# Expert gate/up projections: split into K halves in the first quad, the up accumulator's PSUM bank, and the third quad's weight loads

A Trainium2 kernel in raw Bass, reviewed for correctness before it was run.

## The reference

~~~python
import jax, jax.numpy as jnp
from jax import lax
import numpy as np
D_MODEL = 1024
BATCH = 1
SEQ = 256
DEPTH = 1
CONV_WIDTH = 512
CONV_KERNEL = 3
N_HEADS = 8
HEAD_DIM = 64
ATTN_WIDTH = N_HEADS * HEAD_DIM
MOBA_BLOCK = 256
MOBA_TOPK = 3
QUERY_CHUNK = 32
N_GROUPS = 4
EXPERTS_PER_GROUP = 8
N_EXPERTS = N_GROUPS * EXPERTS_PER_GROUP
EXPERT_TOPK = 2
D_EXPERT = 256
LN_EPS = 1e-5
IN_COLS = 3 * CONV_WIDTH + 3 * ATTN_WIDTH + 2 * D_MODEL
SPLITS = [CONV_WIDTH, 2 * CONV_WIDTH, 3 * CONV_WIDTH,
          3 * CONV_WIDTH + ATTN_WIDTH, 3 * CONV_WIDTH + 2 * ATTN_WIDTH,
          3 * CONV_WIDTH + 3 * ATTN_WIDTH, 3 * CONV_WIDTH + 3 * ATTN_WIDTH + D_MODEL]
kernel_name = 'hybrid_conv_moba_hmoe'
def layer_norm(x, g, b):
    xf = x.astype(jnp.float32)
    mu = jnp.mean(xf, axis=-1, keepdims=True)
    var = jnp.mean(jnp.square(xf - mu), axis=-1, keepdims=True)
    return ((xf - mu) * lax.rsqrt(var + LN_EPS) * g + b).astype(x.dtype)
def causal_depthwise_conv(u, w):
    return lax.conv_general_dilated(
        u, w[:, None, :].astype(u.dtype), window_strides=(1,),
        padding=[(CONV_KERNEL - 1, 0)], dimension_numbers=('NWC', 'WIO', 'NWC'),
        feature_group_count=u.shape[-1])
def alibi_slopes():
    return jnp.asarray(2.0 ** (-8.0 * np.arange(1, N_HEADS + 1) / N_HEADS), jnp.float32)
def moba_attention(q, k, v, slopes):
    nb_, h_, s_, hd = q.shape
    s_pad = -(-s_ // MOBA_BLOCK) * MOBA_BLOCK
    pad = ((0, 0), (0, 0), (0, s_pad - s_), (0, 0))
    nblk = s_pad // MOBA_BLOCK
    kb = jnp.pad(k, pad).reshape(nb_, h_, nblk, MOBA_BLOCK, hd)
    vb = jnp.pad(v, pad).reshape(nb_, h_, nblk, MOBA_BLOCK, hd)
    kmean = jnp.mean(kb, axis=3)
    topk = min(MOBA_TOPK, nblk)
    n_chunks = s_ // QUERY_CHUNK
    qc = q.reshape(nb_, h_, n_chunks, QUERY_CHUNK, hd).transpose(2, 0, 1, 3, 4)
    scale = HEAD_DIM ** -0.5
    bidx = jnp.arange(nb_)[:, None, None, None]
    hidx = jnp.arange(h_)[None, :, None, None]
    offs = jnp.arange(MOBA_BLOCK)
    blk_ids = jnp.arange(nblk)
    def chunk_step(args):
        ci, qi = args
        t = ci * QUERY_CHUNK + jnp.arange(QUERY_CHUNK)
        own = (ci * QUERY_CHUNK) // MOBA_BLOCK
        gate = jnp.einsum('bhqd,bhnd->bhqn', qi, kmean).astype(jnp.float32)
        gate = jnp.where(blk_ids < own, gate, -jnp.inf)
        _, sel = lax.top_k(gate, topk)
        sel_valid = sel < own
        k_sel = kb[bidx, hidx, sel]
        v_sel = vb[bidx, hidx, sel]
        pos_past = sel[..., None] * MOBA_BLOCK + offs
        s_past = jnp.einsum('bhqd,bhqnkd->bhqnk', qi, k_sel).astype(jnp.float32) * scale
        s_past = s_past - slopes[:, None, None, None] * (t[:, None, None] - pos_past)
        s_past = jnp.where(sel_valid[..., None], s_past, -jnp.inf)
        k_own = lax.dynamic_slice_in_dim(kb, own, 1, axis=2)[:, :, 0]
        v_own = lax.dynamic_slice_in_dim(vb, own, 1, axis=2)[:, :, 0]
        pos_own = own * MOBA_BLOCK + offs
        s_own = jnp.einsum('bhqd,bhkd->bhqk', qi, k_own).astype(jnp.float32) * scale
        s_own = s_own - slopes[:, None, None] * (t[:, None] - pos_own)
        s_own = jnp.where(pos_own <= t[:, None], s_own, -jnp.inf)
        scores = jnp.concatenate(
            [s_past.reshape(nb_, h_, QUERY_CHUNK, topk * MOBA_BLOCK), s_own], axis=-1)
        p = jax.nn.softmax(scores, axis=-1).astype(v.dtype)
        p_past = p[..., :topk * MOBA_BLOCK].reshape(nb_, h_, QUERY_CHUNK, topk, MOBA_BLOCK)
        p_own = p[..., topk * MOBA_BLOCK:]
        return (jnp.einsum('bhqnk,bhqnkd->bhqd', p_past, v_sel)
                + jnp.einsum('bhqk,bhkd->bhqd', p_own, v_own))
    out = lax.map(chunk_step, (jnp.arange(n_chunks), qc))
    return out.transpose(1, 2, 0, 3, 4).reshape(nb_, h_, s_, hd)
def hybrid_mixer(x, w_in, conv_w, w_out_conv, w_out_attn, w_o, slopes):
    nb_, s_, _ = x.shape
    proj = jnp.einsum('bsd,dc->bsc', x, w_in)
    c_b, c_c, c_x, q, k, v, g_a, g_b = jnp.split(proj, SPLITS, axis=-1)
    y_conv = jnp.einsum('bsc,cd->bsd', c_b * causal_depthwise_conv(c_c * c_x, conv_w), w_out_conv)
    heads = lambda z: z.reshape(nb_, s_, N_HEADS, HEAD_DIM).transpose(0, 2, 1, 3)
    o = moba_attention(heads(q), heads(k), heads(v), slopes)
    o = o.transpose(0, 2, 1, 3).reshape(nb_, s_, ATTN_WIDTH)
    y_attn = jnp.einsum('bsc,cd->bsd', o, w_out_attn)
    y = jax.nn.sigmoid(g_a) * y_conv + jax.nn.sigmoid(g_b) * y_attn
    return jnp.einsum('bsd,de->bse', y, w_o)
def hierarchical_moe(x, w_router_group, w_router_expert, w_gate, w_up, w_down):
    nb_, s_, d_ = x.shape
    xt = x.reshape(-1, d_)
    g_prob = jax.nn.softmax((xt @ w_router_group).astype(jnp.float32), axis=-1)
    g_top_p, g_top = lax.top_k(g_prob, 1)
    e_logits = (xt @ w_router_expert).astype(jnp.float32).reshape(-1, N_GROUPS, EXPERTS_PER_GROUP)
    e_in_group = jnp.take_along_axis(e_logits, g_top[:, :, None], axis=1)[:, 0]
    e_top_logit, e_top = lax.top_k(e_in_group, EXPERT_TOPK)
    gate = g_top_p * jax.nn.softmax(e_top_logit, axis=-1)
    expert_id = g_top * EXPERTS_PER_GROUP + e_top
    combine = jnp.sum(jax.nn.one_hot(expert_id, N_EXPERTS, dtype=jnp.float32)
                      * gate[..., None], axis=1)
    h = (jax.nn.silu(jnp.einsum('td,edf->tef', xt, w_gate))
         * jnp.einsum('td,edf->tef', xt, w_up)
         * combine[..., None].astype(x.dtype))
    return jnp.einsum('tef,efd->td', h, w_down).reshape(nb_, s_, d_)
def setup_inputs(seed: int = 0) -> dict:
    key = jax.random.key(seed)
    ks = jax.random.split(key, 16)
    beta = (8.0 * DEPTH) ** -0.25
    nrm = lambda k, shape, sc: jax.random.normal(k, shape, jnp.float32) * sc
    ones = lambda n: jnp.ones((n,), jnp.float32)
    col_scale = jnp.concatenate([
        ones(CONV_WIDTH), ones(CONV_WIDTH), beta * ones(CONV_WIDTH),
        ones(ATTN_WIDTH), ones(ATTN_WIDTH), beta * ones(ATTN_WIDTH), ones(2 * D_MODEL)])
    return {
        'x': nrm(ks[0], (BATCH, SEQ, D_MODEL), 1.0),
        'w_in': nrm(ks[1], (DEPTH, D_MODEL, IN_COLS), D_MODEL ** -0.5) * col_scale,
        'conv_w': nrm(ks[2], (DEPTH, CONV_KERNEL, CONV_WIDTH), CONV_KERNEL ** -0.5),
        'w_out_conv': nrm(ks[3], (DEPTH, CONV_WIDTH, D_MODEL), beta * CONV_WIDTH ** -0.5),
        'w_out_attn': nrm(ks[4], (DEPTH, ATTN_WIDTH, D_MODEL), beta * ATTN_WIDTH ** -0.5),
        'w_o': nrm(ks[5], (DEPTH, D_MODEL, D_MODEL), beta * D_MODEL ** -0.5),
        'ln1_g': 1.0 + nrm(ks[6], (DEPTH, D_MODEL), 0.02),
        'ln1_b': nrm(ks[7], (DEPTH, D_MODEL), 0.02),
        'w_router_group': nrm(ks[8], (DEPTH, D_MODEL, N_GROUPS), D_MODEL ** -0.5),
        'w_router_expert': nrm(ks[9], (DEPTH, D_MODEL, N_EXPERTS), D_MODEL ** -0.5),
        'w_gate': nrm(ks[10], (DEPTH, N_EXPERTS, D_MODEL, D_EXPERT), beta * D_MODEL ** -0.5),
        'w_up': nrm(ks[11], (DEPTH, N_EXPERTS, D_MODEL, D_EXPERT), beta * D_MODEL ** -0.5),
        'w_down': nrm(ks[12], (DEPTH, N_EXPERTS, D_EXPERT, D_MODEL), beta * D_EXPERT ** -0.5),
        'ln2_g': 1.0 + nrm(ks[13], (DEPTH, D_MODEL), 0.02),
        'ln2_b': nrm(ks[14], (DEPTH, D_MODEL), 0.02),
    }
def reference(x, w_in, conv_w, w_out_conv, w_out_attn, w_o, ln1_g, ln1_b,
              w_router_group, w_router_expert, w_gate, w_up, w_down, ln2_g, ln2_b):
    alpha = (2.0 * DEPTH) ** 0.25
    slopes = alibi_slopes()
    for l in range(DEPTH):
        mix = hybrid_mixer(x, w_in[l], conv_w[l], w_out_conv[l], w_out_attn[l], w_o[l], slopes)
        x = layer_norm(alpha * x + mix, ln1_g[l], ln1_b[l])
        ffn = hierarchical_moe(x, w_router_group[l], w_router_expert[l], w_gate[l], w_up[l], w_down[l])
        x = layer_norm(alpha * x + ffn, ln2_g[l], ln2_b[l])
    return x
_drawn_inputs = setup_inputs
def setup_inputs(seed=0):
    import zlib
    import numpy as np
    out = dict(_drawn_inputs(seed))
    spreads = {}
    factors = {'ln1_b': 2.755, 'ln2_g': 7.51, 'ln2_b': 7.873, 'ln1_g': 2.675}
    for name, (base, spread) in spreads.items():
        noise = np.random.default_rng([zlib.crc32(name.encode()), seed]).standard_normal(out[name].shape)
        drawn = base * np.exp(spread * noise) if base else spread * noise
        out[name] = __import__('jax').numpy.asarray(drawn.astype(out[name].dtype))
    for name, factor in factors.items():
        out[name] = (out[name] * factor).astype(out[name].dtype)
    return out
~~~

## The kernel before

This version passed the check below.

Parts that the change does not touch are left out, as marked.

~~~python
import numpy as np
import concourse.bass as bass
from concourse import mybir
from contextlib import ExitStack
F32 = mybir.dt.float32
F32R = mybir.dt.float32r
BF16 = mybir.dt.bfloat16
I32 = mybir.dt.int32
ALU = mybir.AluOpType
ACT = mybir.ActivationFunctionType
AX = mybir.AxisListType
P = 128
SEQ, DM = 256, 1024
TT = SEQ // P
KC = DM // P
CW, AW = 512, 512
CC = CW // P
NH, HD = 8, 64
NG, EPG, DE = 4, 8, 256
NE = NG * EPG
FC = DE // P
QE = 4
NQ = NE // QE
SLOTS = P // QE
NL = NG + NE
EPS = 1e-5
ALPHA = 2.0 ** 0.25
SCALE = HD ** -0.5
MASKED = -1e30
MAX_ROUNDS = NQ + TT * SEQ // SLOTS
N_CONSTS = 11
N_SMALL = 16 * 7
FAR = 1000000
COL_B, COL_C, COL_X, COL_Q, COL_K, COL_V = (CW * i for i in range(6))
COL_GA = 3 * CW + 3 * AW
COL_GB = COL_GA + DM
GRP = 2 * P
NRAW, NSPL = 2, 4
HALF = 512
X1_PARTS = TT
Y_PIECES = ((4, 0, HALF), (5, HALF, HALF + HALF // 2), (6, HALF + HALF // 2, DM))
NY = len(Y_PIECES)
WARM_X, WARM_UNIT, WARM_NORM = 4, 4, 4
WARM_ROUND = 4, 3
WARM_LAST = 2, 4, 6
WARM_ROUTE = 9
KHALF = KC // 2
KPARTS = ((0, 2), (2, KHALF), (KHALF, KC))
XG_BANK = 4, 7, 5
NK = len(KPARTS)
def hybrid_block(nc, x, w_in, conv_w, w_out_conv, w_out_attn, w_o, ln1_g, ln1_b,
                 w_router_group, w_router_expert, w_gate, w_up, w_down, ln2_g, ln2_b, out):
    x_v = x[0, :, :].rearrange("(t p) d -> p t d", p=P)
    out_v = out[0, :, :].rearrange("(t p) d -> p t d", p=P)
    win_v = w_in[0, :, :].rearrange("(p k) c -> p k c", k=KC)
    wc_v = w_out_conv[0, :, :].rearrange("(j p) d -> p j d", p=P)
    wa_v = w_out_attn[0, :, :].rearrange("(j p) d -> p j d", p=P)
    wo_v = w_o[0, :, :].rearrange("(j p) d -> p j d", p=P)
    convw_v = conv_w[0, :, :].rearrange("i (j p) -> p j i", p=P)
    gcol_v = ln1_g[0, :].rearrange("(p k) -> p k", k=KC)
    bcol_v = ln1_b[0, :].rearrange("(p k) -> p k", k=KC)
    wrg_v = w_router_group[0, :, :].rearrange("(p k) g -> p k g", k=KC)
    wre_v = w_router_expert[0, :, :].rearrange("(p k) e -> p k e", k=KC)
    wg_v = w_gate[0, :, :, :].rearrange("e (p k) f -> p e k f", k=KC)
    wu_v = w_up[0, :, :, :].rearrange("e (p k) f -> p e k f", k=KC)
    wd_v = w_down[0, :, :, :].rearrange("e (p j) d -> p e j d", j=FC)
    ctx = ExitStack()
    with ctx:
        def sb(name, shape, dt=F32, where=ctx):
            return where.enter_context(nc.sbuf_tensor(name, shape, dt))
        def sem(name):
            return ctx.enter_context(nc.semaphore(name))
        x1_scope = ExitStack()
        x1 = sb("x1", [P, TT, DM], where=x1_scope)
        x1_scope.close()
        dn_x_scope = ExitStack()
        dn_x = sb("dn_x", [P, FC, DM], where=dn_x_scope)
        dn_x_scope.close()
        x1n = sb("x1n", [P, TT, DM])
        pick = sb("pick", [P, TT, QE, SLOTS])
        rank = sb("rank", [P, TT, NE])
        ident = sb("ident", [P, P])
        gcol = sb("gcol", [P, KC])
        bcol = sb("bcol", [P, KC])
        slot_id = sb("slot_id", [P, SLOTS])
        half_neg = sb("half_neg", [P, TT])
        stats = sb("stats", [P, TT, 2, 6])
# ... lines 88 to 92 left out
        comb = sb("comb", [P, TT, NE])
        gu0 = sb("gu0", [P, QE, 2, KC, DE])
        dn_scope = ExitStack()
        qT = sb("qT", [P, CC, SEQ], where=dn_scope)
# ... lines 97 to 195 left out
        group_key = sb("group_key", [P, NG], where=route_scope)
        round_id = sb("round_id", [P, MAX_ROUNDS + 1], where=route_scope)
        neg_mean = sb("neg_mean", [P, TT], where=route_scope)
        rounds_f = sb("rounds_f", [P, 4, 16], where=route_scope)
        both = sb("both", [P, NL], where=route_scope)
        route_scope.close()
        rt_scope.close()
        offs_scope.close()
        dn_r = sb("dn_r", [P, FC, DM])
        bank = [ctx.enter_context(nc.psum_tensor(f"bank{i}", [P, HALF], F32)) for i in range(8)]
        gu = [gu0, gu1]
        dn_early = [dn_z, dn_o, dn_x, dn_r]
        NE_EARLY = len(dn_early)
        result = gu0[:, 0, 0, :, :].rearrange("p k c -> p (k c)").rearrange("p (t d) -> p t d", t=TT)
        spare = gu0[:, 0, 1, :, :].rearrange("p k c -> p (k c)")
        scaled, less_scaled, centred = (spare[:, i * HALF:(i + 1) * HALF] for i in range(3))
        by_rstd, by_mean = (gu0[:, 1, i, 0, 0:TT * P].rearrange("p (t s) -> p t s", t=TT) for i in range(2))
        e_in, e_out = share[:, 0, :, :], share[:, 1, :, :]
        x_in = [sem(f"x_in{t}") for t in range(TT)]
        first_in = [sem(f"first_in{h}") for h in range(2)]
        first_hi = sem("first_hi")
        first_lo = sem("first_lo")
        small_in = sem("small_in")
        raw_in = [sem(f"raw_in{i}") for i in range(NRAW)]
        ln_in = sem("ln_in")
        gu_in = [sem(f"gu_in{i}") for i in range(2)]
        dn_in = [sem(f"dn_in{i}") for i in range(2)]
        gate2_in = sem("gate2_in")
        dn_early_in = sem("dn_early_in")
        ln_row_done = sem("ln_row_done")
        ln2_in = sem("ln2_in")
        ln2_done = sem("ln2_done")
        dn_cols_in = {i: sem(f"dn_cols_in{i}") for i in range(1, NY)}
        dn_first_rows_in = sem("dn_first_rows_in")
        dn_left_in = [sem(f"dn_left_in{j}") for j in range(FC)]
        last_up_end = sem("last_up_end")
        last_gu_in = [[sem(f"last_gu_in{c}{e}") for e in range(QE)] for c in range(2)]
        out_done = sem("out_done")
        ident_done = sem("ident_done")
        consts = sem("consts")
        pool_link = sem("pool_link")
        xT_ps = sem("xT_ps")
        xh_done = sem("xh_done")
        xl_done = sem("xl_done")
        hi_done = sem("hi_done")
        lo_done = sem("lo_done")
        unit_done = sem("unit_done")
        evac_a = sem("evac_a")
        evac_v = sem("evac_v")
        score_ps = sem("score_ps")
        score_sb = sem("score_sb")
        exp_done = sem("exp_done")
        prob_done = sem("prob_done")
        pT_ps = sem("pT_ps")
        pT_done = sem("pT_done")
# ... lines 251 to 311 left out
        NA = len(phase_a)
        PB = NA + len(lead)
        JP = KC // 2
        START = {"q": COL_Q, "k": COL_K, "v": COL_V, "cc": COL_C, "cx": COL_X, "cb": COL_B,
# ... lines 316 to 319 left out
        UNITS = 2 * len(sequence)
        U0 = 2 * PB
        UPJ = 8
        APART_AT = P // 2
        AHEAD = NSPL - 2
        UA = 12
        LAST_PROBS = UA + 3 * CC
# ... lines 327 to 335 left out
        def _(sp):
            def load_pair(slot, kind, idx, first=False):
                s = raw_in[slot]
                dst = raw[:, slot, :].rearrange("p (k c) -> p k c", k=KC)
                if kind in START:
                    for i, k in enumerate((0, KC // 2)):
                        sp.dma_start(dst[:, k:k + KC // 2, :],
                                     win_v[:, k:k + KC // 2, bass.ds(idx * GRP + START[kind], GRP)]
                                     ).then_inc(first_in[i] if first else s, 16)
                elif kind == "ca":
                    sp.dma_start(dst[:, 0:CC, :], wc_v[:, :, bass.ds(idx * GRP, GRP)]).then_inc(s, 16)
                    sp.dma_start(dst[:, CC:KC, :], wa_v[:, :, bass.ds(idx * GRP, GRP)]).then_inc(s, 16)
                else:
                    for i in range(2):
                        sp.dma_start(dst[:, :, i * P:(i + 1) * P],
                                     wo_v[:, bass.ds(idx * 2 + i, 1), :].rearrange(
                                         "p a (k c) -> p (a k) c", k=KC)).then_inc(s, 16)
            def load_gu(h, q, experts=range(QE), parts=range(2)):
                for c in parts:
                    for e in experts:
                        sp.dma_start(gu[h][:, e, c, :, :],
                                     (wg_v, wu_v)[c][:, bass.ds(q * QE + e, 1), :, :]).then_inc(gu_in[h], 16)
            def load_dn_one(q, e):
                sp.dma_start(dn[:, bass.ds(e, 1), :, :],
# ... lines 360 to 363 left out
            def load_dn_cols(i, q):
                _, lo, hi = Y_PIECES[i]
                if i == 0:
                    for j in range(FC):
                        sp.dma_start(dn[:, :, j, lo:hi],
                                     wd_v[:, q * QE:(q + 1) * QE, j, lo:hi]).then_inc(dn_left_in[j], 16)
                    sp.dma_start(dn[:, :, 0, hi:DM],
                                 wd_v[:, q * QE:(q + 1) * QE, 0, hi:DM]).then_inc(dn_first_rows_in, 16)
                else:
                    sp.dma_start(dn[:, :, 1, lo:hi],
                                 wd_v[:, q * QE:(q + 1) * QE, 1, lo:hi]).then_inc(dn_cols_in[i], 16)
            def load_last_gu(c):
                for e in range(QE):
                    for i in range(2 if c and e == QE - 1 else 1):
                        ks = slice(i * KHALF, (i + 1) * KHALF) if c and e == QE - 1 else slice(0, KC)
                        sp.dma_start(gu[(NQ - 1) % 2][:, e, c, ks, :],
                                     (wg_v, wu_v)[c][:, (NQ - 1) * QE + e, ks, :]
                                     ).then_inc(last_up_end if i else last_gu_in[c][e], 16)
            for t in range(TT):
                sp.dma_start(x1[:, t, :], x_v[:, t, :]).then_inc(x_in[t], 16)
            ahead = [(e, c) for e in range(QE) for c in range(2)]
            for n in range(PB):
                if n >= NRAW:
                    sp.wait_ge(lo_done, 2 * (n - NRAW + 1))
                load_pair(n % NRAW, *sequence[n], first=n == 0)
                if n >= 4 and n not in (7, 10, 14):
                    e, c = ahead.pop(0)
                    sp.dma_start(gu0[:, e, c, :, :], (wg_v, wu_v)[c][:, e, :, :]).then_inc(gu_in[0], 16)
            assert not ahead
            for j in range(JP - 1):
# ... lines 394 to 403 left out
            sp.wait_ge(lo_done, 2 * (n - NRAW + 1))
            load_pair(n % NRAW, *sequence[n])
            def load_dn_early(i, rows=slice(0, FC)):
                sp.dma_start(dn_early[i][:, rows, :], wd_v[:, QE + i, rows, :]).then_inc(dn_early_in, 16)
            sp.wait_ge(unit_done, UNITS - 6)
            load_gu(1, 1, [0])
            sp.wait_ge(lo_done, UNITS - 2)
            load_gu(1, 1, [1], parts=[0])
            sp.wait_ge(unit_done, UNITS - 4)
            load_dn_early(0)
            sp.wait_ge(lo_done, UNITS)
            load_gu(1, 1, [1], parts=[1])
            sp.wait_ge(unit_done, UNITS - 2)
            load_gu(1, 1, [2, 3], parts=[0])
            sp.wait_ge(acc_done, 2 * TT)
            load_gu(1, 1, [2, 3], parts=[1])
            sp.wait_ge(parts_ps, TT)
            load_dn_early(1)
            sp.wait_ge(x1p_done, TT)
            load_dn_early(2)
            sp.wait_ge(routed, 1)
            load_dn_early(3, slice(0, 1))
            sp.wait_ge(rounds_done, 1)
            load_dn_early(3, slice(1, FC))
            def through(q):
                return sp.value_load(bounds[0:1, bass.ds(q, 1)], min_val=1, max_val=MAX_ROUNDS)
            over = through(1)
            for i in range(2):
                ks = slice(i * KHALF, (i + 1) * KHALF)
                sp.wait_ge(gate_ps[i], over)
                for e in range(QE):
                    sp.dma_start(gu0[:, e, 0, ks, :], wg_v[:, 2 * QE + e, ks, :]).then_inc(gate2_in, 16)
            sp.wait_ge(gu_ps, over)
            load_gu(0, 2, parts=[1])
            sp.wait_ge(y_ps, NY * over)
            load_dn(2)
            sp.wait_ge(gu_ps, through(2))
            load_gu(1, 3, parts=[0])
            sp.wait_ge(y_ps, NY * through(2))
            for i, v in enumerate((ln1_g, ln1_b)):
                sp.dma_start(ln_row[0:1, i, :], v[0:1, :]).then_inc(ln_in, 16)
            load_gu(1, 3, parts=[1])
            sp.wait_ge(y_ps, NY * through(3))
            load_dn(3)
            for q in range(4, NQ - 1):
                sp.wait_ge(gu_ps, through(q - 1))
                load_gu(q % 2, q)
                sp.wait_ge(y_ps, NY * through(q))
                load_dn(q)
            sp.wait_ge(gu_ps, through(NQ - 2))
            for c in range(2):
                load_last_gu(c)
            sp.wait_ge(y_ps, NY * through(NQ - 1))
            for i in range(NY):
                load_dn_cols(i, NQ - 1)
            for t, h in ((0, 1), (0, 0), (1, 1)):
                cols = slice(h * HALF, (h + 1) * HALF)
                sp.wait_ge(result_done[t][h], 1)
                sp.dma_start(out_v[:, t, cols], result[:, t, cols]).then_inc(out_done, 16)
            sp.wait_ge(out_done, 16 * 2 * TT)
        @block.gpsimd
        def _(pool):
# ... lines 466 to 487 left out
            const(pool.memset(zeros_b[:, :], 0.0))
            const(pool.iota(slot_id[:, :], pattern=[[1, SLOTS]], base=FAR, channel_multiplier=0,
                            allow_small_or_imprecise_dtypes=True))
            const(pool.iota(group_key[:, :], pattern=[[-1, NG]], base=NG, channel_multiplier=0,
# ... lines 492 to 528 left out
        def _(act):
# ... lines 530 to 574 left out
            for n in range(2):
                for h in range(2):
                    act.wait_ge(first_in[h], 16)
                    ks = slice(h * KC // 2, (h + 1) * KC // 2)
                    ins = act.activation(wh[:, n, :].rearrange("p (k c) -> p k c", k=KC)[:, ks, :],
                                         raw[:, 0, :].rearrange("p (k c) -> p k c", k=KC)
                                         [:, ks, n * P:(n + 1) * P], ACT.Copy)
                    ins.then_inc(hi_done if h else first_hi, 1)
            for n in range(2, NSPL):
                high(n)
# ... lines 585 to 647 left out
            def take_gathered(n):
                for i in range(NK - 1):
                    act.wait_ge(xg_ps, NK * n - (NK - 1) + i)
                    lo = KPARTS[i][0]
                    for k in range(*KPARTS[i]):
                        act.activation(xg[:, k, :], bank[XG_BANK[i]][:, (k - lo) * P:(k - lo + 1) * P], ACT.Identity,
                                       scale=gcol[:, k:k + 1], bias=bcol[:, k:k + 1]).then_inc(xg_a, 1)
            def compute(n):
                act.wait_ge(gate_ps[1], n)
                act.activation(sg[:, :], bank[6][:, 0:DE], ACT.Sigmoid).then_inc(sg_done, 1)
                act.wait_ge(hT_ps, n)
                act.activation(hT[:, :, :], bank[4][:, 0:SEQ].rearrange("p (j s) -> p j s", j=FC),
# ... lines 660 to 663 left out
                for i in (0, 2):
                    b, lo, hi = Y_PIECES[i]
                    act.wait_ge(y_ps, NY * n - (NY - 1) + i)
                    act.activation(ys[:, lo:hi], bank[b][:, 0:hi - lo], ACT.Copy).then_inc(y_taken[i], 1)
            act.wait_ge(gexp_in, 1)
            act.activation(e_out, e_in, ACT.Exp).then_inc(gexp_done, 1)
# ... lines 670 to 690 left out
        def _(dve):
# ... lines 692 to 733 left out
            def x_low(b):
# ... lines 735 to 737 left out
                dve.tensor_tensor(xl[:, ks, cols], bank[b][:, :].rearrange("p (k s) -> p k s", k=KHALF),
                                  xh[:, ks, cols].bitcast(F32), ALU.subtract).then_inc(xl_done, 1)
            for b in range(2 * TT):
                x_low(b)
            for n in range(2):
                for h in range(2):
                    dve.wait_ge(hi_done if h else first_hi, n + 1)
                    ks = slice(h * KC // 2, (h + 1) * KC // 2)
                    ins = dve.tensor_tensor(wl[:, n, :].rearrange("p (k c) -> p k c", k=KC)[:, ks, :],
# ... lines 747 to 749 left out
                                            ALU.subtract)
                    ins.then_inc(lo_done if h else first_lo, 1)
            for n in range(2, NSPL):
                low(n)
# ... lines 754 to 849 left out
            link(ins)
            def over(v, n):
                return v.unsqueeze(2).to_broadcast([P, TT, n])
            def first_max(v, key, n, top, eq, hot, scratch, op=ALU.is_equal):
# ... lines 854 to 886 left out
            dve.tensor_tensor(chosen[:, :, :], hot1, hot2, ALU.add).then_inc(routed, 1)
            dve.tensor_tensor(e_in[:, :, 0:NG], gl, over(gtop, NG), ALU.subtract)
            dve.tensor_tensor(e_in[:, :, NG], top2, top1, ALU.subtract).then_inc(gexp_in, 1)
            dve.wait_ge(rank_ps, 1)
# ... lines 891 to 894 left out
            def pick_slots(quad):
                for t in range(TT):
                    dve.tensor_tensor(pick[:, t, :, :],
                                      slot_id[:, :].unsqueeze(1).to_broadcast([P, QE, SLOTS]),
                                      rank[:, t, bass.ds(quad * QE, QE)].unsqueeze(2).to_broadcast(
                                          [P, QE, SLOTS]), ALU.is_equal).then_inc(pick_done, 1)
            pick_slots(0)
            link(dve.tensor_reduce(rf[:, 0, NQ:2 * NQ], counts, AX.X, ALU.max))
            dve.engine_nop().then_inc(rank_read, 1)
            link(dve.tensor_scalar(ri, rf[:, 0, NQ:2 * NQ], float(SLOTS - 1), None, ALU.add))
            link(dve.tensor_scalar(ri, ri, SLOTS.bit_length() - 1, None, ALU.logical_shift_right))
            link(dve.tensor_scalar(rf[:, 0, NQ:2 * NQ], ri, 1.0, None, ALU.max))
            for i in range(3):
# ... lines 908 to 917 left out
            def take_gathered(n):
                dve.wait_ge(xg_ps, NK * n)
                for k in range(KC // 2, KC):
                    dve.tensor_scalar(xg[:, k, :], bank[5][:, k % 4 * P:(k % 4 + 1) * P],
                                      gcol[:, k:k + 1], bcol[:, k:k + 1], ALU.mult, ALU.add).then_inc(xg_v, 1)
            dve.wait_ge(gexp_done, 1)
            link(dve.tensor_reduce(gsum, e_out[:, :, 0:NG], AX.X, ALU.add))
            link(dve.scalar_tensor_tensor(w1, e_out[:, :, NG], 1.0, gsum, ALU.add, ALU.mult))
            link(dve.reciprocal(w1, w1))
            link(dve.tensor_tensor(w2, w1, e_out[:, :, NG], ALU.mult))
            dve.tensor_tensor(comb[:, :, :], hot1, over(w1, NE), ALU.mult)
            link(dve.tensor_tensor(part[:, :, :], hot2, over(w2, NE), ALU.mult))
            link(dve.tensor_tensor(comb[:, :, :], comb[:, :, :], part[:, :, :], ALU.add))
            def weigh_slots(n, quad):
                dve.wait_ge(pick_done, 2 * n)
                for t in range(TT):
                    dve.tensor_tensor(pick[:, t, :, :], pick[:, t, :, :],
                                      comb[:, t, bass.ds(quad * QE, QE)].unsqueeze(2).to_broadcast(
                                          [P, QE, SLOTS]), ALU.mult).then_inc(pickw_done, 1)
                dve.tensor_scalar(rank[:, :, bass.ds(quad * QE, QE)], rank[:, :, bass.ds(quad * QE, QE)],
                                  float(-SLOTS), None, ALU.add).then_inc(round_link, 1)
            def compute(c, coming):
                dve.wait_ge(sg_done, c + 1)
                dve.tensor_tensor(sg[:, :], sg[:, :], bank[6][:, 0:DE],
                                  ALU.mult).then_inc(round_link, 1)
                dve.wait_ge(round_link, 2 * c + 2)
                dve.wait_ge(gu_ps, c + 1)
                dve.tensor_tensor(hs[:, :], sg[:, :], bank[5][:, 0:DE],
                                  ALU.mult).then_inc(bank_free[6], 1)
                dve.wait_ge(put_ps, c + 1)
                pick_slots(coming)
            def take_y(c):
                b, lo, hi = Y_PIECES[1]
                dve.wait_ge(y_ps, NY * c + 2)
                dve.tensor_copy(ys[:, lo:hi], bank[b][:, 0:hi - lo]).then_inc(y_taken[1], 1)
            take_gathered(1)
            weigh_slots(1, 0)
            dve.wait_ge(rounds_done, 1)
            last = dve.value_load(bounds[0:1, NQ + 1:NQ + 2], min_val=NQ - 1, max_val=MAX_ROUNDS)
            with dve.Fori(0, last) as c:
                coming = dve.value_load(quad_of[0:1, bass.ds(c + 1, 1)], min_val=0, max_val=NQ - 1)
                compute(c, coming)
                take_y(c)
                take_gathered(c + 2)
                weigh_slots(c + 2, coming)
            compute(last, NQ - 1)
            first = 2 * TT + TT * NY * last
            dve.wait_ge(ln2_done, 2)
            dve.tensor_scalar(less_scaled, lng[:, 0:HALF], -1.0, None, ALU.mult)
            dve.wait_ge(added, first + 1)
            dve.bn_stats(stats[:, 0, 0, :], bank[0][:, :])
            take_y(last)
            dve.wait_ge(added, first + TT)
            dve.bn_stats(stats[:, 1, 0, :], bank[2][:, :])
            dve.tensor_tensor(scaled, bank[0][:, :], lng[:, 0:HALF], ALU.mult).then_inc(scaled_done, 1)
# ... lines 973 to 976 left out
            def centre(dst, t, h):
                cols = slice(h * HALF, (h + 1) * HALF)
                return dve.scalar_tensor_tensor(dst, bank[2 * t + h][:, :], moments[:, t, 0:1], lng[:, cols],
                                                ALU.subtract, ALU.mult)
            def finish(t, h):
                cols = slice(h * HALF, (h + 1) * HALF)
                dve.scalar_tensor_tensor(result[:, t, cols], result[:, t, cols], rstd[:, t:t + 1], lnb[:, cols],
                                         ALU.mult, ALU.add).then_inc(result_done[t][h], 1)
# ... lines 985 to 992 left out
        def _(pe):
            def low_words(n):
                s = n % NSPL
                return (wh[:, s, :].rearrange("p (k c) -> p k c", k=KC),
                        wl[:, s, :].rearrange("p (k c) -> p k c", k=KC))
            def product(dst, n, ks, high_in, low_in):
                h, l = low_words(n)
                for i, k in enumerate(ks):
                    for w, v in ((h, high_in), (h, low_in), (l, high_in)):
                        mm = pe.matmul(dst, w[:, k, :], v[:, i, :], start=(i == 0 and w is h and v is high_in),
                                       stop=(i == len(ks) - 1 and w is l))
                return mm
            def first_product(dst, n):
                h, l = low_words(n)
                for g in range(2):
                    ks = range(g * KHALF, (g + 1) * KHALF)
                    if n == 0:
                        pe.wait_ge(xh_done, TT + g + 1)
                    pe.wait_ge(hi_done if g else first_hi, n + 1)
                    for k in ks:
                        pe.matmul(dst, h[:, k, :], xh[:, k, :], start=(k == 0), stop=False)
                    if n == 0:
                        pe.wait_ge(xl_done, TT + g + 1)
                    for k in ks:
                        pe.matmul(dst, h[:, k, :], xl[:, k, :], start=False, stop=False)
                    pe.wait_ge(lo_done if g else first_lo, n + 1)
                    for k in ks:
                        mm = pe.matmul(dst, l[:, k, :], xh[:, k, :], start=False, stop=(k == KC - 1))
# ... lines 1021 to 1037 left out
            def add_residual():
                for t in range(TT):
                    for h in range(2):
                        pe.matmul(bank[2 * t + h][:, :], ident[:, :], x1n[:, t, h * HALF:(h + 1) * HALF],
                                  start=False, stop=True, skip_group_check=True).then_inc(added, 1)
            def branches(n, j, m):
                pe.wait_ge(lo_done, UPJ * j + n + 1)
# ... lines 1045 to 1098 left out
            for n in range(U0):
# ... lines 1100 to 1113 left out
                if n < 2 * NA:
                    if n >= 2:
                        on_act, count = evacuated(n - 2)
                        pe.wait_ge(evac_a if on_act else evac_v, count)
                    dst = bank[4 + n % 2][:, 0:SEQ]
                else:
                    on_act, count = evacuated(2 * NA - 1 - (n == 2 * NA))
                    if c < 2 and kind == "ga":
                        pe.wait_ge(evac_a if on_act else evac_v, count)
                    half = 0 if kind == "ga" else 1
                    dst = bank[4 + n % 2][:, half * SEQ:(half + 1) * SEQ]
# ... lines 1125 to 1179 left out
            def logit_parts(t):
                for k in range(KC):
                    if t and k % KHALF == 0:
                        pe.wait_ge(bank_free[6 + k // KHALF], 1)
                    at = APART_AT * (k % 2)
                    mm = pe.matmul(bank[4 + t][at:at + NL, 0:P], wr[:, k, 0:NL], x1T[:, k, t * P:(t + 1) * P],
                                   start=False, stop=True, skip_group_check=True)
                mm.then_inc(parts_ps, 1)
            def logits(t):
                pe.wait_ge(lT_done, t + 1)
                return pe.matmul(bank[4][:, t * NL:(t + 1) * NL], lT[:, t, :], both[:, :],
                                 start=True, stop=True, skip_group_check=True)
            pe.wait_ge(bias_read, 1)
            transpose_tile(0)
# ... lines 1194 to 1210 left out
            pe.matmul(bank[5][:, TT * NE:(TT + 1) * NE], ones_b[:, :], second,
                      start=False, stop=True).then_inc(rank_ps, 1)
            def gather(c, parts):
                for i in parts:
                    lo, hi = KPARTS[i]
                    for k in range(lo, hi):
                        for t in range(TT):
                            if k == 0:
                                pe.wait_ge(pick_done, 2 * c + t + 1)
                            mm = pe.matmul(bank[XG_BANK[i]][:, (k - lo) * P:(k - lo + 1) * P], x1p[:, t, k, :],
                                           pick[:, t, :, :].rearrange("p e s -> p (e s)"),
                                           start=(t == 0), stop=(t == TT - 1))
                    mm.then_inc(xg_ps, 1)
            pe.wait_ge(x1p_done, TT)
            def dn_loaded(q):
                if q == 1:
                    pe.wait_ge(dn_early_in, 16 * (NE_EARLY + 1))
                else:
                    pe.wait_ge(dn_in[q % 2], 16 * QE * ((q - q % 2) // 2 + 1 - q % 2))
            def dn_of(q, e):
                return dn_early[e] if q == 1 else dn[:, e, :, :]
            def quad(q, first, half, loads, last_quad):
                    w = gu[half]
                    end = pe.alloc_register(f"end{q}")
                    with pe.Fori(first, end) as c:
                        gather(c, range(NK - 1 if q == 0 else NK))
                        pe.wait_ge(bank_free[6], c + 1)
                        if not last_quad:
                            pe.wait_ge(gu_in[half], 16 * QE * (2 * loads - (half == 0 and loads > 1)))
                        if q == 2:
                            pe.wait_ge(gate2_in, 16 * QE * 2)
                        for part in range(2):
                            if last_quad:
                                for e in range(QE):
                                    pe.wait_ge(last_gu_in[part][e], 16)
                                    if part and e < QE - 1:
                                        stay_warm(WARM_LAST[e])
                            for k in range(KC):
                                if last_quad and part == 1 and k == KHALF:
                                    pe.wait_ge(last_up_end, 16)
                                if q == 0 and part == 0 and k == KHALF:
                                    pe.wait_ge(rank_read, 1)
                                    gather(c, [NK - 1])
                                if part == 0 and k < KC // 2:
                                    pe.wait_ge(xg_a, KC // 2 * c + k + 1)
                                elif part == 0:
                                    pe.wait_ge(xg_v, KC // 2 * c + k - KC // 2 + 1)
                                for e in range(QE):
                                    g = slice(SLOTS * e, SLOTS * (e + 1))
                                    mm = pe.matmul(bank[6 - part][g, 0:DE], xg[:, k, g],
                                                   w[:, e, part, k, :],
                                                   start=(k == 0), stop=(k == KC - 1), skip_group_check=True)
                                if part == 0 and k % KHALF == KHALF - 1:
                                    mm.then_inc(gate_ps[k // KHALF], 1)
                            if part == 1:
                                mm.then_inc(gu_ps, 1)
                        pe.wait_ge(pickw_done, 2 * c + 2)
                        for t in range(TT):
                            mm = pe.transpose(bank[7][:, SEQ + t * P:SEQ + (t + 1) * P],
                                              pick[:, t, :, :].rearrange("p e s -> p (e s)"), ident[:, :])
                        mm.then_inc(put_ps, 1)
                        if q == 0:
                            pe.wait_ge(rounds_done, 1)
                        upto = pe.value_load(bounds[0:1, q + 1:q + 2], min_val=1, max_val=MAX_ROUNDS)
                        pe.reg_mov(end, upto)
                        pe.wait_ge(bank_free[6], c + 2)
                        for j in range(FC):
                            mm = pe.transpose(bank[4][:, j * P:(j + 1) * P], hs[:, j::FC],
                                              ident[:, :])
                        mm.then_inc(hT_ps, 1)
                        stay_warm(WARM_ROUND[1], 5)
                        pe.wait_ge(hT_done, c + 1)
                        def down(i, rows=range(FC)):
                            b, lo, hi = Y_PIECES[i]
                            if last_quad and i == 0:
                                pe.wait_ge(dn_left_in[rows[0]], 16)
                            elif last_quad:
                                pe.wait_ge(dn_cols_in[i] if FC - 1 in rows else dn_first_rows_in, 16)
                            elif i == 0:
                                dn_loaded(q)
                            for j in rows:
                                for e in range(QE):
                                    g = slice(SLOTS * e, SLOTS * (e + 1))
                                    mm = pe.matmul(bank[b][g, 0:hi - lo], hT[:, j, g], dn_of(q, e)[:, j, lo:hi],
                                                   start=(j == 0), stop=(j == FC - 1), skip_group_check=True)
                            if FC - 1 in rows:
                                mm.then_inc(y_ps, 1)
                        def scatter(i, tiles=range(TT)):
                            _, lo, hi = Y_PIECES[i]
                            pe.wait_ge(y_taken[i], c + 1)
                            if i == 0:
                                pe.wait_ge(put_done, c + 1)
                            for t in tiles:
                                pe.matmul(bank[2 * t + lo // HALF][:, lo % HALF:lo % HALF + hi - lo],
                                          put[:, t * P:(t + 1) * P], ys[:, lo:hi], start=False, stop=True,
                                          skip_group_check=True).then_inc(added, 1)
                        if last_quad:
                            down(0, [0])
# ... lines 1309 to 1314 left out
                            for t in range(TT):
                                scatter(1, [t])
                                scatter(2, [t])
                        else:
                            for i in range(NY):
                                down(i)
# ... lines 1321 to 1336 left out
            pe.matmul(bank[4][:, :], by_mean[:, 0, :], less_scaled, start=False, stop=True,
                      skip_group_check=True).then_inc(normed_ps[0], 1)
            pe.wait_ge(diag_done, 3)
            pe.wait_ge(centred_done, 1)
            pe.matmul(bank[7][:, :], by_rstd[:, 1, :], centred, start=False, stop=True,
                      skip_group_check=True).then_inc(normed_ps[1], 1)
_INS = ['x', 'w_in', 'conv_w', 'w_out_conv', 'w_out_attn', 'w_o', 'ln1_g', 'ln1_b',
        'w_router_group', 'w_router_expert', 'w_gate', 'w_up', 'w_down', 'ln2_g', 'ln2_b']
def kernel(**inputs):
# ... lines 1346 to 1351 left out
    for name in _INS:
        a = _np.ascontiguousarray(inputs[name])
        arrays[f"in_{name}"] = a
        args.append(nc.dram_tensor(f"in_{name}", a.shape, _mybir.dt.from_np(a.dtype),
                                   kind="ExternalInput").ap())
    args.append(nc.dram_tensor("out_0", (1, SEQ, DM), _mybir.dt.float32, kind="ExternalOutput").ap())
# ... lines 1358 to 1361 left out
~~~

## The change

In the first expert quad, the PE now runs the gate and up products over the first half of K before it needs the last gathered slice. This gives it more work while the router's counts in bank 5 are still being read. The up accumulator moves from bank 5 to bank 4 so that the late gather into bank 5 can fall in the middle of an open up accumulation. Weight regions of `gu0` are now released in quarters (gate low, up low, gate high, up high). The sync queue therefore refills each quarter for quad 2 as soon as its last reader is done, counted on `quad2_in`.

~~~diff
--- before.py
+++ after.py
@@ -46,8 +46,9 @@
 WARM_ROUTE = 9
 KHALF = KC // 2
 KPARTS = ((0, 2), (2, KHALF), (KHALF, KC))
 XG_BANK = 4, 7, 5
+GU_BANK = 6, 4
 NK = len(KPARTS)
 def hybrid_block(nc, x, w_in, conv_w, w_out_conv, w_out_attn, w_o, ln1_g, ln1_b,
                  w_router_group, w_router_expert, w_gate, w_up, w_down, ln2_g, ln2_b, out):
     x_v = x[0, :, :].rearrange("(t p) d -> p t d", p=P)
@@ -219,9 +220,10 @@
         raw_in = [sem(f"raw_in{i}") for i in range(NRAW)]
         ln_in = sem("ln_in")
         gu_in = [sem(f"gu_in{i}") for i in range(2)]
         dn_in = [sem(f"dn_in{i}") for i in range(2)]
-        gate2_in = sem("gate2_in")
+        quad2_in = sem("quad2_in")
+        up_half_ps = sem("up_half_ps")
         dn_early_in = sem("dn_early_in")
         ln_row_done = sem("ln_row_done")
         ln2_in = sem("ln2_in")
         ln2_done = sem("ln2_done")
@@ -427,15 +429,15 @@
             load_dn_early(3, slice(1, FC))
             def through(q):
                 return sp.value_load(bounds[0:1, bass.ds(q, 1)], min_val=1, max_val=MAX_ROUNDS)
             over = through(1)
-            for i in range(2):
-                ks = slice(i * KHALF, (i + 1) * KHALF)
-                sp.wait_ge(gate_ps[i], over)
-                for e in range(QE):
-                    sp.dma_start(gu0[:, e, 0, ks, :], wg_v[:, 2 * QE + e, ks, :]).then_inc(gate2_in, 16)
-            sp.wait_ge(gu_ps, over)
-            load_gu(0, 2, parts=[1])
+            for half in range(2):
+                ks = slice(half * KHALF, (half + 1) * KHALF)
+                for part in range(2):
+                    sp.wait_ge((gate_ps[half], gu_ps if half else up_half_ps)[part], over)
+                    for e in range(QE):
+                        sp.dma_start(gu0[:, e, part, ks, :],
+                                     (wg_v, wu_v)[part][:, 2 * QE + e, ks, :]).then_inc(quad2_in, 16)
             sp.wait_ge(y_ps, NY * over)
             load_dn(2)
             sp.wait_ge(gu_ps, through(2))
             load_gu(1, 3, parts=[0])
@@ -941,9 +943,9 @@
                 dve.tensor_tensor(sg[:, :], sg[:, :], bank[6][:, 0:DE],
                                   ALU.mult).then_inc(round_link, 1)
                 dve.wait_ge(round_link, 2 * c + 2)
                 dve.wait_ge(gu_ps, c + 1)
-                dve.tensor_tensor(hs[:, :], sg[:, :], bank[5][:, 0:DE],
+                dve.tensor_tensor(hs[:, :], sg[:, :], bank[GU_BANK[1]][:, 0:DE],
                                   ALU.mult).then_inc(bank_free[6], 1)
                 dve.wait_ge(put_ps, c + 1)
                 pick_slots(coming)
             def take_y(c):
@@ -1235,32 +1237,40 @@
                     with pe.Fori(first, end) as c:
                         gather(c, range(NK - 1 if q == 0 else NK))
                         pe.wait_ge(bank_free[6], c + 1)
                         if not last_quad:
-                            pe.wait_ge(gu_in[half], 16 * QE * (2 * loads - (half == 0 and loads > 1)))
+                            pe.wait_ge(gu_in[half], 16 * QE * 2 * (loads - (half == 0 and loads > 1)))
                         if q == 2:
-                            pe.wait_ge(gate2_in, 16 * QE * 2)
-                        for part in range(2):
+                            pe.wait_ge(quad2_in, 16 * QE * 4)
+                        def gate_up(part, k):
+                            if part == 0 and k < KHALF:
+                                pe.wait_ge(xg_a, KHALF * c + k + 1)
+                            elif part == 0:
+                                pe.wait_ge(xg_v, KHALF * c + k - KHALF + 1)
+                            for e in range(QE):
+                                g = slice(SLOTS * e, SLOTS * (e + 1))
+                                mm = pe.matmul(bank[GU_BANK[part]][g, 0:DE], xg[:, k, g], w[:, e, part, k, :],
+                                               start=(k == 0), stop=(k == KC - 1), skip_group_check=True)
+                            return mm
+                        if q == 0:
+                            for lo in (0, KHALF):
+                                if lo:
+                                    pe.wait_ge(rank_read, 1)
+                                    gather(c, [NK - 1])
+                                for part in range(2):
+                                    for k in range(lo, lo + KHALF):
+                                        mm = gate_up(part, k)
+                                    mm.then_inc(gate_ps[lo // KHALF] if part == 0 else gu_ps if lo else up_half_ps, 1)
+                        for part in range(2) if q else ():
                             if last_quad:
                                 for e in range(QE):
                                     pe.wait_ge(last_gu_in[part][e], 16)
                                     if part and e < QE - 1:
                                         stay_warm(WARM_LAST[e])
                             for k in range(KC):
                                 if last_quad and part == 1 and k == KHALF:
                                     pe.wait_ge(last_up_end, 16)
-                                if q == 0 and part == 0 and k == KHALF:
-                                    pe.wait_ge(rank_read, 1)
-                                    gather(c, [NK - 1])
-                                if part == 0 and k < KC // 2:
-                                    pe.wait_ge(xg_a, KC // 2 * c + k + 1)
-                                elif part == 0:
-                                    pe.wait_ge(xg_v, KC // 2 * c + k - KC // 2 + 1)
-                                for e in range(QE):
-                                    g = slice(SLOTS * e, SLOTS * (e + 1))
-                                    mm = pe.matmul(bank[6 - part][g, 0:DE], xg[:, k, g],
-                                                   w[:, e, part, k, :],
-                                                   start=(k == 0), stop=(k == KC - 1), skip_group_check=True)
+                                mm = gate_up(part, k)
                                 if part == 0 and k % KHALF == KHALF - 1:
                                     mm.then_inc(gate_ps[k // KHALF], 1)
                             if part == 1:
                                 mm.then_inc(gu_ps, 1)
~~~

## The check

The check is the build for the chip, then a run in the instruction-level simulator with its race detector on. The run must end, and the outputs must be finite and agree with the reference within bounds. The ways it can end:

A. it passes
B. a data race: two accesses to the same memory (SBUF, PSUM or DRAM) that nothing orders, a PSUM bank conflict among them
C. a semaphore race: a wait that different increments can meet, or an increment or clear that is not ordered with a wait and can change what the wait sees
D. deadlock or hang: instructions wait on each other for ever, whether the build finds the cycle, the simulator stops, or the run times out
E. NaN or inf turns up in an output or on the way
F. wrong values: finite, but they differ from the reference by more than the check allows
G. a read of memory that was never written or still holds another tile's data, or an access out of bounds
H. the build refuses the kernel: no space, an operand or instruction that the hardware rules do not allow, or a check of the builder such as low-precision accumulation
I. the chip stops the program with an error

## The review, before the run

The riskiest part is bank 4. Within one round it now holds gathered slices 0–1, the up accumulator, the transposed `hs` and Y piece 0.

**Gather to up.** ACT reads bank 4 for k=0,1 and increments `xg_a` once per k, four per round. `gate_up(0, k)` waits `KHALF * c + k + 1`. In quad 0 the first up matmul follows gate k=0..3, so `xg_a` is at least 4c+4 and both reads of bank 4 are over. In later quads all eight gate steps come first. Safe.

**Up to DVE.** `hs` reads `bank[GU_BANK[1]]` after `gu_ps >= c + 1`. `gu_ps` is attached to the k=7, e=3 up matmul on both paths. After that the PE writes only bank 7 (the `pick` transposes) until `pe.wait_ge(bank_free[6], c + 2)`. The `hs` instruction makes that increment, so the `hT` transposes into bank 4 follow its read.

**hT, Y piece 0, next gather.** These are ordered by `hT_done` and `y_taken[0]`, as before.

**Open accumulations in quad 0.** Gate (bank 6) and up (bank 4) stay open while `gather(c, [NK - 1])` starts groups in bank 5. A starting matmul clears written-bits only in its own bank and quadrants, as the Trainium skill's PSUM page says. Neither partial sum is disturbed. `start=(k == 0)` and `stop=(k == KC - 1)` still bracket one ascending pass over k, so the numerics are unchanged.

**Bank 5.** Its readers are the rank counts (`rank_read`), DVE's gathered slices (`xg_v`, awaited at gate k=4..7) and Y piece 1 (`y_taken[1]`). `stay_warm(WARM_ROUND[1], 5)` comes after all eight gate steps, so it no longer needs the `hs` read to free bank 5. Safe.

**`stay_warm(WARM_LAST[e])`.** The body and default bank are not shown. The calls stand before the up k loop. Even if they target bank 4, ACT has read it and k=0 restarts every quadrant.

**Counts on `gu_in[0]`.** Quad 0 loads 8 DMAs, giving 128. Quad 2 now adds nothing, quad 4 brings it to 256 and quad 6 to 384. The waits `16 * QE * 2 * (loads - ...)` give 128, 128, 256 and 384 for loads=1..4. Half 1 gives 128, 256 and 384 for quads 1, 3 and 5.

**`quad2_in`.** There are 2 halves × 2 parts × 4 experts = 16 DMAs, or 256. The wait is `16 * QE * 4` = 256, the full total, so no partial completion can satisfy it.

**Release of `gu0`.** `over` is `bounds[1]`, which is also quad 0's loop end. Only quad 0 increments `up_half_ps`, once per trip, so it reaches exactly `over`. The conditional `gate_ps[lo // KHALF] if part == 0 else gu_ps if lo else up_half_ps` gives gate low, up low, gate high, up high. SP waits in that same order, and each DMA touches only the quarter just released.

**Deadlock.** In quad 0 the PE waits on ACT for `xg_a`, and on DVE for `rank_read` and `xg_v`. `take_gathered(1)` on DVE follows `rank_read` in program order and needs `xg_ps >= 3`, which the late gather supplies. Up low has no wait of its own on DVE. SP's new waits come from PE work that does not depend on those SP loads.

**`xg` reuse.** Up low reads slices 0–3, and DVE fills 4–7 only after the late gather, which follows up low in PE order. The next round's writes need the next gather, which follows in PE order.

**First round.** The gather already wrote bank 4 here after `pick_done`, so older routing reads of that bank were already closed.

**Build.** `for part in range(2) if q else ():` parses as a conditional iterable, and q is a Python int. Shapes and access patterns match the earlier gate loads. One semaphore is added on balance. All visible uses of `gate2_in` are renamed.

Least trust: the bank 4 hand-over between up, `hs` and `hT`, together with the unseen body of `stay_warm`.

A 91%, B 3%, C 1%, D 1.5%, E 0.3%, F 1.5%, G 0.5%, H 1%, I 0.2%.

Forecast: A.

## The result

The version passed the check. It also gave the right result on a Trainium2 chip.

## Which parts matter

Each of these was run through the same check:

- the change without its part at lines 1251 to 1262 (from `if q == 0 and part == 0 and k == KHALF:`) of the kernel before: gave wrong values ("output 0 (1, 256, 1024): relative error 1.962e-01 (under 2e-2 is asked for); farthest at (0, 65, 711): 3.777254581451416 for -5.758366584777832")

## Why

**Producer and consumer name the same bank.** `gate_up` writes `bank[GU_BANK[part]]`, and DVE forms `hs` from `bank[GU_BANK[1]][:, 0:DE]`. Both mean bank 4 for up, in every quad.

The run with one part left out shows what this agreement is worth. Without the part at lines 1251 to 1262, the loop for the later quads keeps the old body, which writes `bank[6 - part]`. Quad 0 still uses `gate_up` and bank 4. For every other quad the up product lands in bank 5, while DVE reads bank 4. There it finds gathered slices 0 and 1 (in the last quad, unless the unprinted `stay_warm` writes bank 4): two slices of 128 columns fill exactly the 256 columns of `0:DE`. Those numbers are finite and the read is ordered, so neither NaN nor a race is expected. The run gave wrong values, with a relative error of 1.962e-01. The bank mismatch is read from the code; the message gives only the error.

**Why up had to leave bank 5.** In quad 0, up low now runs before `pe.wait_ge(rank_read, 1)`, while bank 5 still holds the counts. The late `gather(c, [NK - 1])` then starts groups over all 512 columns of bank 5. An up sum left open there would have lost its first half. `GU_BANK = 6, 4` keeps both open sums out of that bank. Up low in bank 5 was not run.

**Bank 4 within a round.**
- ACT reads slices 0 and 1 before up writes. The gate matmuls for k=0..3 come first and wait `KHALF * c + k + 1`, so `xg_a` has reached 4c+4. Putting up before gate would drop this cover (not run).
- DVE reads up after `gu_ps`, which the last up matmul increments.
- The `hT` transposes overwrite the bank only after `pe.wait_ge(bank_free[6], c + 2)`. The `hs` instruction makes that increment.

**Counts.**
- `quad2_in` receives 2 × 2 × 4 DMAs of 16, or 256, and the wait is `16 * QE * 4` = 256.
- Quad 2 no longer adds to `gu_in[0]`. The new expression asks for 128, 128, 256 and 384 at loads 1 to 4. The old one asks for 128, 192, 320 and 448. Keeping the old one would leave the PE short by 64 from the second load on (not run).

**Refill of `gu0`.** SP waits for gate low, up low, gate high and up high, in the order in which the PE signals them. Each is compared with `over`, the trip count of quad 0. Each of the four, `up_half_ps` included, rises once per trip of quad 0, so SP refills a quarter only after its last trip. Waiting on `gate_ps` alone before refilling up could have overwritten live weights, since up's reads come after that increment (not run).

**Numerics.** Each accumulator still takes k from 0 to 7 in ascending order, with `start=(k == 0)` and `stop=(k == KC - 1)`.

**What stays open.** The one part left out tests only the bank agreement. The waits and counts rest on the code, together with the passing check and its race detector. The body of `stay_warm` is not printed, so its bank in the last quad cannot be read here. No time was shown, so whether the new order gains any is not settled.

## On a chip

This version gave the right result on a Trainium2 chip, as the result states, so the values are confirmed there for that run. A simulator pass alone is no proof for the chip; the Trainium skill's PSUM page says the hardware does not arbitrate PSUM bank collisions but raises an error and can return wrong data. How many chip runs or inputs were tried is not shown.

## The review in hindsight

The forecast was right. The deciding step was the walk through bank 4: "After that the PE writes only bank 7 (the `pick` transposes) until `pe.wait_ge(bank_free[6], c + 2)`", together with the `xg_a` count of 4c+4 before the first up matmul. These close both ends of the accumulator's new tenancy. The arithmetic for `gu_in[0]` and `quad2_in` was done with real totals and holds.

One check was left implicit. The review quoted DVE's read of `bank[GU_BANK[1]]` and noted that `gu_ps` is raised "on both paths". It did not say that both PE paths, quad 0 and the later quads, write that same bank. The shared helper `gate_up` settles it in one line, and the run with a part left out shows that this agreement carries the result. Naming `stay_warm` as unseen was fair, because its body is not printed.

## What to carry to other kernels

When an accumulator moves to another PSUM bank, list every path that writes it and every engine that reads it, and check that all name the new bank. Here, one path left on the old bank gave finite, wrong values. Before placing a new group whose first matmul has `start=True` inside an open accumulation, check that it starts in another bank or other quadrants. The Trainium skill's PSUM page says a starting matmul clears the written-bits of its whole bank in the quadrants it writes, and that no error is raised.
